# A change to a kernel

A Trainium2 kernel in raw Bass. Each change is traced through the code before it is run; then its result is given, and at the end why.

## The inputs

From the reference program:

~~~python
D_MODEL = 1024
BATCH = 1
SEQ = 128
DEPTH = 2
DEC_BATCH = 1
DEC_SEQ = 512
PAST_LEN = 128
GRID_W = 64
H_A = 4
D_A = 64
H_B = 4
D_B = 128
CONV_K = 5
CHUNK = 64
H_C = 4
D_C = 128
WIN_R = 8
WIN_C = 16
N_EXPERTS = 16
D_EXPERT = 1024
EC_FACTOR = 2
Q_BLOCK = 128
ROPE_BASE = 10000.0
EPS = 1e-6
NEG = -1e30
W_A = H_A * 2 * D_A
W_B = H_B * D_B
W_C = H_C * D_C
SPLIT_SIZES = (W_A, W_A, W_A,
               W_B, W_B, W_B, W_B,
               2 * H_B, 2 * H_B,
               W_C, W_C, W_C,
               D_MODEL, D_MODEL, D_MODEL)
D_IN = 3 * W_A + 4 * W_B + 4 * H_B + 3 * W_C + 3 * D_MODEL
kernel_name = 'hybrid_diffusion_prefix_trunk_step'
_drawn_inputs = setup_inputs
def setup_inputs(seed: int = 0) -> dict:
    key = jax.random.key(seed)
    keys = iter(jax.random.split(key, 40))
    def nrm(shape, scale):
        return jax.random.normal(next(keys), shape, jnp.float32) * scale
    D = D_MODEL
    dt = jnp.exp(jax.random.uniform(next(keys), (DEPTH, 2, H_B), jnp.float32, math.log(1e-3), math.log(1e-1)))
    return {
        'x_prompt': nrm((BATCH, SEQ, D), 1.0),
        'x_sample': nrm((DEC_BATCH, DEC_SEQ, D), 1.0),
        'c': nrm((DEC_BATCH, D), 1.0),
        'cache_diff_k': nrm((DEC_BATCH, DEPTH, PAST_LEN, H_A, 2 * D_A), 1.0),
        'cache_diff_v': nrm((DEC_BATCH, DEPTH, PAST_LEN, H_A, 2 * D_A), 1.0),
        'cache_na_k': nrm((DEC_BATCH, DEPTH, PAST_LEN, H_C, D_C), 1.0),
        'cache_na_v': nrm((DEC_BATCH, DEPTH, PAST_LEN, H_C, D_C), 1.0),
        'state_delta': nrm((DEC_BATCH, DEPTH, 2, H_B, D_B, D_B), 0.1),
        'c_ctx': nrm((D,), 1.0),
        'w_ada': nrm((DEPTH, D, 6 * D), 0.5 * D ** -0.5),
        'b_ada': nrm((DEPTH, 6 * D), 0.02),
        'g_norm1': 1.0 + nrm((DEPTH, D), 0.02),
        'g_norm2': 1.0 + nrm((DEPTH, D), 0.02),
        'w_in': nrm((DEPTH, D, D_IN), D ** -0.5),
        'conv_w': nrm((DEPTH, CONV_K, 3 * W_B), CONV_K ** -0.5),
        'a_log': jnp.log(jax.random.uniform(next(keys), (DEPTH, 2, H_B), jnp.float32, 1.0, 16.0)),
        'dt_bias': jnp.log(jnp.expm1(dt)),
        'g_onorm': 1.0 + nrm((DEPTH, D_B), 0.02),
        'lam_qk': nrm((DEPTH, 4, D_A), 0.1),
        'g_subln': 1.0 + nrm((DEPTH, 2 * D_A), 0.02),
        'rpb': nrm((DEPTH, H_C, 2 * WIN_R - 1, 2 * WIN_C - 1), 0.1),
        'w_br_a': nrm((DEPTH, W_A, D), W_A ** -0.5),
        'w_br_b': nrm((DEPTH, W_B, D), W_B ** -0.5),
        'w_br_c': nrm((DEPTH, W_C, D), W_C ** -0.5),
        'w_out': nrm((DEPTH, D, D), D ** -0.5),
        'w_router': nrm((DEPTH, D, N_EXPERTS), D ** -0.5),
        'w_e_gate': nrm((DEPTH, N_EXPERTS, D, D_EXPERT), D ** -0.5),
        'w_e_up': nrm((DEPTH, N_EXPERTS, D, D_EXPERT), D ** -0.5),
        'w_e_down': nrm((DEPTH, N_EXPERTS, D_EXPERT, D), D_EXPERT ** -0.5),
        'g_final': 1.0 + nrm((D,), 0.02),
    }
def setup_inputs(seed=0):
    import zlib
    import numpy as np
    out = dict(_drawn_inputs(seed))
    spreads = {}
    factors = {'cache_na_k': 3.719,
     'cache_na_v': 3.182,
     'state_delta': 3.342,
     'g_norm2': 6.615,
     'g_onorm': 8.0,
     'g_subln': 8.0,
     'rpb': 64.0,
     'g_final': 8.555}
    for name, (base, spread) in spreads.items():
        noise = np.random.default_rng([zlib.crc32(name.encode()), seed]).standard_normal(out[name].shape)
        drawn = base * np.exp(spread * noise) if base else spread * noise
        out[name] = __import__('jax').numpy.asarray(drawn.astype(out[name].dtype))
    for name, factor in factors.items():
        out[name] = (out[name] * factor).astype(out[name].dtype)
    return out
~~~

## The kernel

This version passes the check below. Parts that the changes do not touch are left out, as marked.

~~~python
import math
from contextlib import ExitStack
import numpy as np
# ... lines 4 to 9 stand in the diff
P = 128
D = 1024
KD = D // P
DEPTH = 2
TS, TP = 512, 128
T = TS + TP
NT = T // P
NTS = TS // P
H = 4
BR = H * P
NE, DE = 16, 1024
SLS = 2 * TS // NE
SLP = 2 * TP // NE
SL = SLS + SLP
NPAIR = NE // 2
SLOTP = 32
NPT = NE * SLOTP // P
GRID_W = 64
GROWS = TS // GRID_W
WIN_R, WIN_C = 8, 16
# ... lines 30 to 62 left out
for _e in range(NE + 1):
    if _e < NE:
        MOE += [(_e, "g0"), (_e, "g1")]
    if _e:
        MOE += [(_e - 1, "d0"), (_e - 1, "d1")]
    if _e < NE:
        MOE += [(_e, "u0"), (_e, "u1")]
MOE_AT = {_m: _q for _q, _m in enumerate(MOE)}
# ... lines 71 to 92 stand in the diff
def side_before(e):
    return sum(1 for s, w in SIDE if s != "rest" and s[0] < e)
assert PRE_CHUNKS % RING == 0 and NMOE % RING == 0
def moe_no(l, e, part):
# ... lines 97 to 108 left out
    return "moe_computed", l * NMOE + q - PRE_CHUNKS + 1
# ... lines 110 to 121 stand in the diff
    i, j = np.arange(P)[:, None], np.arange(P)[None, :]
    put("ident", np.eye(P))
    put("tri", np.concatenate([i >= j, i <= j], 1) * 1.0)
    put("strict", np.concatenate([i > j, i < j], 1) * 1.0)
# ... lines 126 to 134 left out
    t = np.arange(TS)
    pos = np.stack([t // GRID_W, t % GRID_W]).astype(np.float32)
    p = np.arange(P) % 64
    ang = (pos[p // 32, :] * inv[p % quarter][:, None]).astype(np.float32)
# ... lines 139 to 147 stand in the diff
NSTAGE = 9
# ... lines 149 to 165 left out
    at, left, out = iter(fill_units()), 0, {}
# ... lines 167 to 192 left out
        self.nc, self.ctx = nc, ctx
# ... lines 194 to 196 left out
class Chain:
    def __init__(self, eng, sem):
        self.eng, self.sem, self.n = eng, sem, 0
    def mark(self, ins):
        ins.then_inc(self.sem, 1)
        self.n += 1
    def wait(self):
        self.eng.wait_ge(self.sem, self.n)
    def link(self, ins):
        self.mark(ins)
        self.wait()
def build(nc, A, O):
    with ExitStack() as ctx:
        sig = Signals(nc, ctx)
        def sb(name, words):
            return ctx.enter_context(nc.sbuf_tensor(name, [P, words], F32))
# ... lines 213 to 215 left out
        cst = sb("cst", CSTW)
# ... lines 217 to 227 left out
        sc = sb("sc", 256)
        stat = sb("stat", 96)
        arena = sb("arena", 26880)
        def C(name):
            o, w = CST[name]
            return cst[:, o:o + w]
        ident = C("ident")
        def at(off, shape):
            n = int(np.prod(shape))
            v = arena[:, off:off + n]
            if len(shape) == 2:
                v = v.rearrange("p (a b) -> p a b", a=shape[0])
            if len(shape) == 3:
                v = v.rearrange("p (a b c) -> p a b c", a=shape[0], b=shape[1])
            return v
# ... lines 243 to 271 left out
        lstage = [[at(o + 512 * j, (512,)) for j in range(5)] for o in (5120, 7680)]
# ... lines 273 to 287 stand in the diff
        Ysc = [at(14848, (D,))] + [at(D * j, (D,)) for j in range(NPAIR - 1)]
        ST = hT[:, 0:7, :].rearrange("p k t -> p (k t)")[:, 0:NPAIR * TS].rearrange("p (j t) -> p j t", j=NPAIR)
        STP = hT[:, 7, 0:NPT * TP].rearrange("p (j t) -> p j t", j=NPT)
        xtok = at(0, (NT, D))
        crow = at(5120, (P,))
        ytok = at(0, (2, D))
        ps = [ctx.enter_context(nc.psum_tensor(f"unit{i}", [P, 512], F32)) for i in range(2)]
# ... lines 295 to 300 stand in the diff
        def h4(ap):
            return ap[:, :].rearrange("p (h c) -> p h c", h=H)
        def tile_t(t):
            return slice(t * P, (t + 1) * P)
# ... lines 305 to 309 left out
        gcum, glast, eg, egl, kds, bexp, gdif = [sc[:, 168 + 4 * i:172 + 4 * i] for i in range(7)]
        lamc = sc[:, 196:197]
        lam4 = sc[:, 197:201]
        mx, nm, rs, cf = [[stat[:, 16 * i + a:16 * i + b] for i in range(2)] for a, b in ((0, 4), (4, 6), (6, 10), (10, 12))]
# ... lines 314 to 320 stand in the diff
            def slot_free(c):
# ... lines 322 to 324 left out
            def load(c, src, words=4096, n=512):
                slot_free(c)
                sp.dma_start(ring[:, c % RING, 0:words].rearrange("p (k n) -> p k n", n=n), src)\
                    .then_inc(sig[f"chunk{c % RING}_loaded"], 16)
            for l in range(DEPTH):
# ... lines 330 to 342 left out
                def store_plan(q):
# ... lines 344 to 347 left out
                    for j in range(5):
                        n = stage_no(name, i, j)
                        sp.wait_ge(sig["unit_emptied"], unit_no(l, name, i, j) + 1)
                        if kind_of(name) == "tm":
                            dst = to[:, 512 * j:512 * j + 512]
                        elif j:
                            dst = to.rearrange("p (h t) -> p h t", h=H)[:, j - 1, 0:TS]
                        else:
                            dst = to.rearrange("p (h t) -> p h t", h=H)[:, :, TS:T]
                        src = stage[n % NSTAGE]
# ... lines 358 to 366 left out
                def store_late(i):
                    to = spill[l, len(SPILLED) + i].rearrange("p (h t) -> p h t", h=H)
                    for j in range(5):
                        sp.wait_ge(sig["late_emptied"], 5 * (2 * l + i) + j + 1)
                        src, dst = lstage[i][j], to[:, j - 1, 0:TS] if j else to[:, :, TS:T]
# ... lines 372 to 421 left out
                for q, (e, part) in enumerate(MOE):
                    w = A[dict(g="w_e_gate", u="w_e_up", d="w_e_down")[part[0]]][l, e].rearrange("(k p) n -> p k n", p=P)
                    half = int(part[1])
# ... lines 425 to 431 stand in the diff
                    .then_inc(sig["cond_loaded"], 16)
            for l in range(DEPTH):
                if l:
                    pool.wait_ge(sig["logits_rowed"], l)
                rows = [(V_BADA, 48, A["b_ada"][l].rearrange("(m p) -> m p", p=P)),
# ... lines 437 to 439 left out
                for r, n, src in rows:
                    pool.dma_start(vrow[r:r + n, :], src).then_inc(sig["vectors_loaded"], 16)
                for j in range(CONV):
                    pool.dma_start(vrow[V_CONV + 12 * j:V_CONV + 12 * j + 12, :],
                                   A["conv_w"][l, j].rearrange("(c p) -> c p", p=P)).then_inc(sig["vectors_loaded"], 16)
# ... lines 445 to 470 left out
                for i, (kk, vv) in enumerate((("cache_diff_k", "cache_diff_v"), ("cache_na_k", "cache_na_v"))):
                    pool.dma_start(ctok[i], A[kk][0, l]).then_inc(sig["cache_loaded"], 16)
                    pool.dma_start(cval[i], A[vv][0, l]).then_inc(sig["cache_loaded"], 16)
                pool.wait_ge(sig["rpb_padded"], 16 * (l + 1))
                for h in range(H):
# ... lines 476 to 478 left out
                    if h >= 2:
                        pool.wait_ge(sig["bias_used"], NTS * (l * H + h - 1))
                    off = (l * H + h) * (2 * WIN_R - 1) * GRID_W * RPW + GRID_W - 1
                    src = bass.AP(scr.tensor, off, [[RPW - 1, GRID_W], [GRID_W * RPW, 2 * WIN_R - 1], [1, GRID_W]])
                    for rr in range(2):
                        pool.dma_start(b[rr * GRID_W:(rr + 1) * GRID_W, rr:rr + 2 * WIN_R - 1, :], src)\
                            .then_inc(sig[f"bias{h % 2}_loaded"], 16)
                    pool.wait_ge(sig[f"bias{h % 2}_loaded"], 32 * (l * H // 2 + h // 2 + 1))
# ... lines 487 to 492 stand in the diff
            tr = nc.tensor.transpose
# ... lines 494 to 498 left out
            def chunk_in(c):
                pe.wait_ge(sig[f"chunk{c % RING}_loaded"], 16 * (c // RING + 1))
# ... lines 501 to 503 left out
            def project(l, name, i, src, kk=KD, wait=None):
                c = chunk_no(l, name, i)
                w = chunk_in(c)
                bank = begin(unit_no(l, name, i))
# ... lines 508 to 514 left out
                for m in range(4):
                    bank = begin(unit_no(l, name, i, 1 + m))
# ... lines 517 to 531 left out
            def fold(l, a):
# ... lines 533 to 536 left out
                    last = mm(W[5][:, 2 * m:2 * m + 2], adarow[a >= 4][:, tile_t(m)], C("fold"), start=True, stop=True)
# ... lines 538 to 549 left out
            def fill_rows(l, name, i):
                w = chunk_in(chunk_no(l, name, i))
                bank = begin(unit_no(l, name, i))
# ... lines 553 to 560 left out
                for m in range(4):
                    bank = begin(unit_no(l, name, i, 1 + m))
# ... lines 563 to 626 left out
            for l in range(DEPTH):
# ... lines 628 to 672 left out
                for i, (d, t) in enumerate(GROUPS):
# ... lines 674 to 733 left out
                    for s, cm in enumerate((c32, c64, c128)):
                        m = 3 * n + s
# ... lines 736 to 742 stand in the diff
                            last = mm(W[4][:, tile_t(h)], gD2[:, h, :], gD[:, h, :], start=True, stop=True)
# ... lines 744 to 750 stand in the diff
                        last = mm(W[1][:, tile_t(h)], gKB[:, h, :], gD[:, h, :], start=True, stop=True)
# ... lines 752 to 784 left out
                for br in range(2):
# ... lines 786 to 802 left out
                    def scores(i):
# ... lines 804 to 807 left out
                        if h < 0:
                            for g in range(H):
                                for c in range(comps):
                                    rows = slice(c * kd, (c + 1) * kd)
# ... lines 812 to 891 left out
                for half in range(2):
                    w = chunk_in(chunk_no(l, "wo", half))
                    bank = begin(unit_no(l, "wo", half))
# ... lines 895 to 899 left out
                    for m in range(4):
                        bank = begin(unit_no(l, "wo", half, 1 + m))
# ... lines 902 to 920 left out
                tr(W[4][0:NE, 0:TP], aff[:, NTS, :], ident).then_inc(sig["aff_turned"], 1)
                for t in range(NT):
                    for half in range(2):
                        n = 2 * NT * l + 2 * t + half
                        if n >= 2:
                            pe.wait_ge(sig["h2_copied"], n - 1)
# ... lines 927 to 961 stand in the diff
                                  start=j == PASSES[part][0], stop=j == PASSES[part][-1])
# ... lines 963 to 994 stand in the diff
                        .rearrange("p a b -> p (a b)").rearrange("p (k n) -> p k n", n=D)
                    kind, half = part[0], int(part[1])
                    big, low = dict(g=(ps[0], W[3]), u=(ps[1], W[4]), d=(W[2], W[5]))[kind]
                    if half == 0 and l * NE + e:
# ... lines 999 to 1002 left out
                        else:
                            pe.wait_ge(sig["left_copied"], l * NE + e)
# ... lines 1005 to 1017 stand in the diff
                                              start=k == 0, stop=k == KD - 1)
                                else:
                                    last = mm(low[SLOTP * c:SLOTP * c + SLOTP, 0:256], xp,
                                              w[:, kk, 256 * c:256 * c + 256], start=k == 0, stop=k == KD - 1)
                    last.then_inc(sig["moe_computed"], 1)
                def turn_hidden(e):
# ... lines 1024 to 1026 left out
                    side_free(side_before(e + 1))
                    for m in range(4):
                        tr(W[0][:, tile_t(m)], hid[:, tile_t(m)], ident)
# ... lines 1030 to 1035 stand in the diff
                    if e:
# ... lines 1037 to 1039 left out
                    if e:
                        expert_chunk(e - 1, "d0")
                        side_work((e, "d"))
                        expert_chunk(e - 1, "d1")
# ... lines 1044 to 1050 stand in the diff
                pe.wait_ge(sig["left_copied"], NE * (l + 1))
                pe.wait_ge(sig["right_copied"], NE * (l + 1))
                if l + 1 < DEPTH:
# ... lines 1054 to 1060 left out
                for k in range(KD):
                    if k >= 1:
                        pe.wait_ge(sig["x_added"], XADDS * (l + 1) - KD + k - 1)
# ... lines 1064 to 1082 left out
        def _(act):
            a_ = nc.scalar.activation
            ch = Chain(act, sig["act_chain"])
            eps = C("eps")
# ... lines 1087 to 1102 left out
            def fold(l, a):
# ... lines 1104 to 1143 left out
            for l in range(DEPTH):
# ... lines 1145 to 1170 left out
                for i, s in enumerate(("qb", "kb", "vb")):
                    if i == 2:
                        act.wait_ge(sig["conv_done"], 12 * l + H)
                    dst = pre[:, (i % 2) * H:(i % 2 + 1) * H, :]
# ... lines 1175 to 1216 left out
                for i, (d, t) in enumerate(GROUPS):
# ... lines 1218 to 1225 left out
                    a_(gLT, h4(W[0]), ACT.Copy).then_inc(sig["lt_ready"], 1)
# ... lines 1227 to 1229 left out
                    a_(gD2, h4(W[1]), ACT.Copy).then_inc(sig["powers_copied"], 1)
                    drain((i, 2))
                    act.wait_ge(sig["powers_computed"], 3 * n + 2)
                    a_(gD4, h4(W[1]), ACT.Copy).then_inc(sig["powers_copied"], 1)
                    drain((i, 3))
                    act.wait_ge(sig["powers_computed"], 3 * n + 3)
                    a_(gD2T, h4(W[1]), ACT.Copy).then_inc(sig["powers_copied"], 1)
                    drain((i, 4))
                    drain((i, 5))
                    act.wait_ge(sig["x3_turned"], n + 1)
# ... lines 1240 to 1246 stand in the diff
                    act.wait_ge(sig["w_computed"], n + 1)
                    a_(gDT, h4(W[1]), ACT.Copy, scale=-1.0).then_inc(sig["w_ready"], 1)
                    drain((i, 13))
                    act.wait_ge(sig["vnew_computed"], n + 1)
                    a_(gD4, h4(W[0]), ACT.Copy).then_inc(sig["vnew_ready"], 1)
# ... lines 1252 to 1259 left out
                a_(orms, orms, ACT.Sqrt, bias=eps, scale=1.0 / P).then_inc(sig["o_rooted"], 1)
# ... lines 1261 to 1369 left out
                def gate_units(name, i, j, half, v, gbase):
                    n = unit_no(l, name, i, j)
                    if half:
                        act.wait_ge(sig["x_added"], v)
                    bank = unit(n)
# ... lines 1375 to 1378 left out
                    for k in range(4):
                        emptied(a_(xtmp[:, k % 2, :], unit(n + 1 + k)[:, :], ACT.Copy,
                                   scale=mod[:, gbase + 4 * half + k, 0:1]))
                        act.wait_ge(sig["x_added"], v + 2 + k)
                        square(2 * l + 1, 4 * half + k)
                for half in range(2):
                    gate_units("wo", half, 0, half, XADDS * l + 5 * half, 16)
                root(2 * l + 1)
# ... lines 1387 to 1392 stand in the diff
                a_(aff, affs, ACT.Exp).then_inc(sig["logits_exp"], 1)
                for half in range(2 * NT):
                    n = 2 * NT * l + half
# ... lines 1396 to 1421 stand in the diff
                        act.wait_ge(sig["hid_turned"], l * NE + e)
# ... lines 1423 to 1429 left out
                def copy_left(e):
                    act.wait_ge(sig["moe_computed"], moe_no(l, e, "d1") + 1)
                    r, rp = SLS * (e % 2), SLOTP * (e % 4)
                    a_(Ysc[e // 2][r:r + SLS, 0:512], W[2][0:SLS, :], ACT.Copy)
                    for c in range(2):
# ... lines 1435 to 1451 stand in the diff
                t, half = n // 2, n % 2
                if t >= 2 and half == 0:
                    act.wait_ge(sig[f"y{t % 2}_stored"], 16 * (t // 2))
                a_(ytok[:, t % 2, 512 * half:512 * half + 512], W[2 + half][:, :], ACT.Copy).then_inc(sig["y_copied"], 1)
                if half:
                    act.wait_ge(sig["y_copied"], n + 1)
                    dst = O["y_sample"][0, tile_t(t), :] if t < NTS else O["y_prompt"][0]
                    act.dma_start(dst, ytok[:, t % 2, :]).then_inc(sig[f"y{t % 2}_stored"], 16)
            act.wait_ge(sig["y0_stored"], 16 * ((NT + 1) // 2))
            act.wait_ge(sig["y1_stored"], 16 * (NT // 2))
            act.wait_ge(sig["new_k_stored"], 32 * DEPTH)
            act.wait_ge(sig["new_v_stored"], 32 * DEPTH)
            act.wait_ge(sig["state_stored"], 32 * DEPTH)
            act.wait_ge(sig["rpb_padded"], 16 * DEPTH)
        @block.vector
        def _(dve):
            v_ = nc.vector
            ch = Chain(dve, sig["vec_chain"])
            TT, TSC, STT = v_.tensor_tensor, v_.tensor_scalar, v_.scalar_tensor_tensor
# ... lines 1471 to 1488 left out
            for l in range(DEPTH):
# ... lines 1490 to 1505 left out
                for i, s in enumerate(("qb", "kb", "vb")):
                    for h in range(H):
# ... lines 1508 to 1511 left out
                        src, dst = pre[:, (i % 2) * H + h, :], cvt[:, m % 2, :]
# ... lines 1513 to 1543 left out
                for i, (d, t) in enumerate(GROUPS):
# ... lines 1545 to 1578 left out
                    TT(gX, gX, h4(W[4]), ALU.add).then_inc(sig["inverse_added"], 1)
# ... lines 1580 to 1582 left out
                    TT(gX, gX, h4(W[2]), ALU.add).then_inc(sig["inverse_added"], 1)
# ... lines 1584 to 1586 left out
                    TT(gX, gX, h4(W[4]), ALU.add).then_inc(sig["inverse_added"], 1)
                    ch.link(TT(c128, gLT, heads(C("m128")), ALU.mult))
                    dve.wait_ge(sig["inverse_added"], 3 * n + 3)
# ... lines 1590 to 1596 stand in the diff
                            ch.wait()
# ... lines 1598 to 1760 left out
                def add_x(n, half):
                    dve.wait_ge(sig["unit_emptied"], n + 1)
                    x = xT[:, 4 * half:4 * half + 4, :]
                    TT(x[:, :, TS:T], x[:, :, TS:T], xtmpp, ALU.add).then_inc(sig["x_added"], 1)
                    for k in range(4):
                        dve.wait_ge(sig["unit_emptied"], n + 2 + k)
                        TT(x[:, k, 0:TS], x[:, k, 0:TS], xtmp[:, k % 2, :], ALU.add).then_inc(sig["x_added"], 1)
                dve.wait_ge(sig["x_moved"], 16 * (2 * l + 2))
                for half in range(2):
                    add_x(unit_no(l, "wo", half), half)
# ... lines 1771 to 1781 stand in the diff
                TT(aff, aff, sof.unsqueeze(2).to_broadcast([P, NT, NE]), ALU.mult).then_inc(sig["aff_ready"], 1)
# ... lines 1783 to 1809 stand in the diff
                    TT(hid, ps[1][:, :], hid, ALU.mult)
                    TT(hidp, W[4][:, 0:256], hidp, ALU.mult).then_inc(sig["hid_ready"], 1)
                def copy_right(e):
# ... lines 1813 to 1818 left out
                    last.then_inc(sig["right_copied"], 1)
                def add_scattered(n, bank, k):
                    dve.wait_ge(sig["scatter_computed"], (XADDS - 10) * l + n + 1)
                    if n >= KD:
                        dve.wait_ge(sig["x_added"], XADDS * l + 10 + (n - KD if n < 2 * KD else KD + k) + 1)
                    x = xT[:, k, 0:TS]
# ... lines 1825 to 1847 stand in the diff
                    keep_vectors(l + 1)
                for half in range(2):
                    dve.wait_ge(sig["scatter_computed"], (XADDS - 10) * l + 2 * KD + half + 1)
# ... lines 1851 to 1853 left out
                    last.then_inc(sig["x_added"], 1)
                for k in range(KD):
                    add_scattered(2 * KD + 2 + k, W[2 + 2 * (k % 2)], k)
                dve.wait_ge(sig["x_added"], XADDS * (l + 1))
# ... lines 1858 to 1861 left out
def kernel(**inputs):
# ... lines 1863 to 1865 left out
    arrays, A, O = {}, {}, {}
    for name, a in list(inputs.items()) + [("consts", constants())]:
        a = np.ascontiguousarray(a)
        arrays[f"in_{name}"] = a
        A[name] = nc.dram_tensor(f"in_{name}", a.shape, F32, kind="ExternalInput").ap()
    for name, shape in _OUTS:
        O[name] = nc.dram_tensor(f"out_{name}", shape, F32, kind="ExternalOutput").ap()
# ... lines 1873 to 1875 left out
~~~

## The check

Each version is built for the chip and then run in the instruction-level simulator with its race detector on. The run must end, and the outputs must be finite and agree with the reference within bounds. A version can fail by a data race, a semaphore race, a deadlock, NaN or inf, wrong values, a read of memory that it has not written, or a refusal by the build. The simulator fills memory that was never written with NaN and refuses most reads of bytes that still belong to an earlier tile.

## Change 1, to the kernel above

~~~diff
--- before.py
+++ after.py
@@ -4,6 +4,7 @@
 import concourse.bass as bass
 from concourse import mybir
 F32 = mybir.dt.float32
+U32 = mybir.dt.uint32
 ALU = mybir.AluOpType
 ACT = mybir.ActivationFunctionType
 AX = mybir.AxisListType.X
@@ -71,22 +72,17 @@
 NMOE = len(MOE)
 LAYER_CHUNKS = PRE_CHUNKS + NMOE
 FIRST_UNITS = KD + 2
-SIDE_SLOTS = [(_e, _w) for _e in range(NE + 1) for _w in "dmu" if (_e < NE if _w == "u" else _e)]
+SIDE_SLOTS = [(_e, _w) for _e in range(1, NE + 1) for _w in "dm"]
 PASSES = [range(0, 4), range(4, 6), range(6, 8)]
-SIDE_WORK = []
-for _k in range(KD):
-    SIDE_WORK += [("gather", 0, _k), ("spread", 0, _k)]
-SIDE_WORK += [("spread", 0, NPAIR + _g) for _g in range(NPT)]
-SIDE_WORK += [("scatter", _p, _k) for _p in range(2) for _k in range(KD)]
+SIDE_WORK = [("scatter", _p, _k) for _p in range(2) for _k in range(KD)]
 SIDE, _at = {}, 0
 for _w in SIDE_WORK:
-    _first = SIDE_SLOTS.index((2 * PASSES[_w[1]][-1] + 2, "u")) if _w[0] == "scatter" else 0
-    _at = max(_at, _first)
+    _at = max(_at, SIDE_SLOTS.index((2 * PASSES[_w[1]][-1] + 3, "d")))
     SIDE[SIDE_SLOTS[_at] if _at < len(SIDE_SLOTS) else "rest", _w] = _at
     _at += 1
 SIDE = [_s for _s in SIDE]
 SIDE_NO = {_w: _i for _i, (_s, _w) in enumerate(SIDE)}
-NGATHER = 3 * KD
+NROWS = 3
 XADDS = 10 + len(PASSES) * KD + 2
 def side_at(slot):
     return [w for s, w in SIDE if s == slot]
@@ -110,12 +106,12 @@
 CST = {}
 _at = 0
 for _n, _w in [("ident", P), ("tri", 2 * P), ("strict", 2 * P), ("blk16", P), ("m32", P), ("m64", P), ("m128", P),
-               ("negm", GRID_W), ("cos", TS), ("sin", TS), ("iota", SLS), ("pm64", 1), ("pm32", 1), ("eps", 1), ("fold", 2)]:
+               ("negm", GRID_W), ("cos", TS), ("sin", TS), ("eps", 1), ("fold", 2), ("iota", T)]:
     CST[_n] = (_at, _w)
     _at += _w
-CSTW = _at
+CSTW = CST["iota"][0]
 def constants():
-    c = np.zeros((P, CSTW), np.float32)
+    c = np.zeros((P, CSTW + T), np.float32)
     def put(name, a):
         o, w = CST[name]
         c[:, o:o + w] = a.reshape(P, w)
@@ -139,9 +135,7 @@
     sign = np.where((p // quarter) % 2 == 0, -1.0, 1.0)[:, None]
     put("cos", np.cos(ang))
     put("sin", np.sin(ang) * sign)
-    put("iota", np.broadcast_to(np.arange(SLS) + 1, (P, SLS)))
-    put("pm64", (np.arange(P) % SLS + 1)[:, None])
-    put("pm32", (np.arange(P) % SLOTP + 1)[:, None])
+    put("iota", np.broadcast_to(np.arange(T), (P, T)))
     put("eps", np.full((P, 1), EPS))
     put("fold", (np.arange(P)[:, None] % 32 == np.arange(2)[None, :]) * 1.0)
     return c
@@ -273,15 +267,15 @@
         gsig = [at(12800, (4, T)), at(17408, (4, T))]
         brs, brsp = at(15360, (2, TS)), at(16384, (H, TP))
         xtmp, xtmpp = at(0, (2, TS)), at(2 * TS, (H, TP))
-        XES, XEP = at(0, (NE, KD, SLS)), at(8192, (NE, KD, SLOTP))
+        XE = [at(20992 + KD * (SLS + SLOTP) * i, (KD, SLS + SLOTP)) for i in range(2)]
+        picked = [at(22528 + D * i, (D,)) for i in range(NROWS)]
         h2tok = at(15872, (NT, D))
-        oneh = at(20992, (NTS, NE * SLS))
-        onehp = at(25088, (NE * SLOTP,))
         aff = at(25600, (NT, NE))
         affs = at(25680, (NT, NE))
-        onesr, posm, affK = at(13824, (T,)), at(25600, (T,)), at(26240, (T,))
-        affT, msk = at(14464, (T,)), at(15104, (T,))
-        post = at(15744, (NT, NE))
+        affK, affT = at(26240, (T,)), at(14464, (T,))
+        best, slot = at(25760, (SL + 16,)), at(25856, (SL + 16,))
+        scol, pcol = at(25952, (2, NPAIR)), at(25968, (2, NPT))
+        iota = at(11264, (T,))
         hid, hidp = at(12288, (512,)), at(12800, (256,))
         hidT, hidTp = at(13056, (4, 2, SLS)), at(13568, (2, 4, SLOTP))
         YP = [at(13824, (D,))] + [at(8192 + D * g, (D,)) for g in range(NPT - 1)]
@@ -295,6 +289,7 @@
         W = [ctx.enter_context(nc.psum_tensor(f"work{i}", [P, 512], F32)) for i in range(6)]
         scr = nc.dram_tensor("rpb_scratch", [DEPTH, H * (2 * WIN_R - 1), GRID_W * (2 * GRID_W - 1)], F32).ap()
         spill = nc.dram_tensor("spill", [DEPTH, len(SPILLED) + len(LATE), P, H * T], F32).ap()
+        h2rows = [nc.dram_tensor(f"h2_rows{l}", [T, D], F32).ap() for l in range(DEPTH)]
         xspill = nc.dram_tensor("x_spill", [DEPTH, P, KD * T], F32).ap()
         RPW = 2 * GRID_W - 1
         rpt = vrow[0:H * (2 * WIN_R - 1), 0:RPW]
@@ -314,7 +309,8 @@
         mxp, nmp, rsp, cfp = [stat[:, 32 + 8 * i:40 + 8 * i] for i in range(4)]
         orms = sc[:, 220:240]
         sof = sc[:, 240:245]
-        top8 = sc[:, 248:256]
+        slotu = ctx.enter_context(nc.sbuf_tensor("slotu", [P, SL + NE], U32))
+        rank, token = slotu[0:NE, 0:SL], slotu[0:SL, SL:SL + NE]
         block = ctx.enter_context(nc.Block())
         @block.sync
         def _(sp):
@@ -425,7 +421,7 @@
                     load(l * LAYER_CHUNKS + PRE_CHUNKS + q, w[:, 4 * half:4 * half + 4, :], n=D)
         @block.gpsimd
         def _(pool):
-            pool.dma_start(cst[:, :], A["consts"]).then_inc(sig["consts_loaded"], 16)
+            pool.dma_start(cst[:, :], A["consts"][:, 0:CSTW]).then_inc(sig["consts_loaded"], 16)
             for i, n in enumerate(("c", "c_ctx", "g_final")):
                 src = A[n][0] if n == "c" else A[n]
                 pool.dma_start(crow[8 * i:8 * i + 8, :], src.rearrange("(k p) -> k p", p=P))\
@@ -487,6 +483,14 @@
                     b3 = b[:, 1:2 * WIN_R - 1, :]
                     pool.tensor_tensor(b3, b3, C("negm").unsqueeze(1).to_broadcast([P, 2 * WIN_R - 2, GRID_W]), ALU.add)\
                         .then_inc(sig["bias_ready"], 1)
+                pool.wait_ge(sig["h2_stored"], 16 * NT * (l + 1))
+                pool.wait_ge(sig["slots_ready"], 3 * l + 2)
+                for e in range(NE):
+                    if e >= NROWS:
+                        pool.wait_ge(sig["rows_turned"], l * NE + e - NROWS + 1)
+                    pool.indirect_dma_start(picked[e % NROWS][0:SL, :], None, h2rows[l],
+                                            bass.IndirectOffsetOnAxis(token[:, e:e + 1], 0))\
+                        .then_inc(sig[f"rows{e % NROWS}_loaded"], 16)
         @block.tensor
         def _(pe):
             mm = nc.tensor.matmul
@@ -736,7 +740,7 @@
                         pe.wait_ge(sig["s_ready"], m + 1)
                         for h in range(H):
                             last = mm(W[2][:, tile_t(h)], cm[:, h, :], gX[:, h, :], start=True, stop=True)
-                        last.then_inc(sig["ct_computed"], 1)
+                        last.then_inc(sig["merge_computed"], 1)
                         fill((i, 7 + 2 * s))
                         pe.wait_ge(sig["y_ready"], m + 1)
                         for h in range(H):
@@ -744,7 +748,7 @@
                         if s < 2:
                             for h in range(H):
                                 last = mm(W[1][:, tile_t(h)], gD[:, h, :], gD2[:, h, :], start=True, stop=True)
-                        last.then_inc(sig["tct_computed"], 1)
+                        last.then_inc(sig["merge_computed"], 1)
                         fill((i, 8 + 2 * s))
                     pe.wait_ge(sig["inverse_ready"], n + 1)
                     for h in range(H):
@@ -927,35 +931,26 @@
                         for k in range(4):
                             last = tr(W[1 + half][:, tile_t(k)], hT[:, 4 * half + k, tile_t(t)], ident)
                         last.then_inc(sig["h2_turned"], 1)
-                pe.wait_ge(sig["slots_ready"], l + 1)
-                for t in range(NT):
-                    last = tr(W[0][:, NE * t:NE * t + NE], posm[0:NE, tile_t(t)], ident[0:NE, 0:NE])
-                last.then_inc(sig["slots_turned"], 1)
+                pe.wait_ge(sig["slots_ready"], 3 * l + 1)
+                tr(W[0][0:SL, 0:NE], slot[0:NE, 0:SL], ident[0:NE, 0:NE]).then_inc(sig["slot_turned"], 1)
+                for i, src in enumerate((slot, best)):
+                    for c in range(2):
+                        mm(W[3][SLS * c:SLS * c + SLS, NE * i:NE * i + NE], src[0:NE, 0:SLS], ident[0:NE, 0:NE],
+                           start=True, stop=True)
+                    for c in range(4):
+                        last = mm(W[4][SLOTP * c:SLOTP * c + SLOTP, NE * i:NE * i + NE], src[0:NE, SLS:SLS + SLOTP],
+                                  ident[0:NE, 0:NE], start=True, stop=True)
+                last.then_inc(sig["slot_turned"], 1)
                 pe.wait_ge(sig["h2_copied"], 2 * NT * (l + 1))
-                def spread(j):
-                    n, e, cols = (SLS, 2 * j, slice(0, TS)) if j < NPAIR else (SLOTP, 4 * (j - NPAIR), slice(TS, T))
-                    for bank, src in ((W[0], posm), (W[1], affK)):
-                        for c in range(P // n):
-                            last = mm(bank[n * c:n * c + n, 0:cols.stop - cols.start],
-                                      ident[0:NE, e + c:e + c + 1].to_broadcast([NE, n]), src[0:NE, cols],
-                                      start=True, stop=True)
-                    last.then_inc(sig["spread_computed"], 1)
-                for i in range(2 * KD):
-                    n = NGATHER * l + i
-                    k, part = i // 2, i % 2
-                    wb = W[i % 4]
-                    if i >= 4:
-                        pe.wait_ge(sig["gathered"], n - 3)
-                    if i < 2:
-                        pe.wait_ge(sig["onehot_ready"], 3 * l + 1 + i)
-                    if part == 0:
-                        for t in range(NTS):
-                            last = mm(wb[:, :], h2tok[:, t, tile_t(k)], oneh[:, t, 0:512],
-                                      start=t == 0, stop=t == NTS - 1)
-                    else:
-                        last = mm(wb[:, :], h2tok[:, NTS, tile_t(k)], onehp, start=True, stop=True)
-                    last.then_inc(sig["gather_computed"], 1)
-                pe.wait_ge(sig["gathered"], NGATHER * l + 2 * KD)
+                pe.wait_ge(sig["slots_ready"], 3 * l + 2)
+                def turn_rows(e):
+                    b = e % NROWS
+                    pe.wait_ge(sig[f"rows{b}_loaded"], 16 * (l * len(range(b, NE, NROWS)) + e // NROWS + 1))
+                    side_free(side_before(e))
+                    n = SLS + SLOTP
+                    for k in range(KD):
+                        last = tr(W[k // 4][:, n * (k % 4):n * (k % 4) + n], picked[b][0:n, tile_t(k)], ident[0:n, 0:n])
+                    last.then_inc(sig["rows_turned"], 1)
                 def scatter(bank, part, k):
                     for j in PASSES[part]:
                         last = mm(bank[:, :], Ysc[j][:, tile_t(k)], ST[:, j, :],
@@ -963,32 +958,15 @@
                     last.then_inc(sig["scatter_computed"], 1)
                 def side_work(slot):
                     for name, part, k in side_at(slot):
-                        n = SIDE_NO[name, part, k]
-                        side_free(n)
-                        if name == "spread":
-                            spread(k)
-                        elif name == "gather":
-                            if k == 0:
-                                pe.wait_ge(sig["onehot_ready"], 3 * (l + 1))
-                            for t in range(NTS):
-                                last = mm(W[1][:, :], h2tok[:, t, tile_t(k)], oneh[:, t, 512:1024],
-                                          start=t == 0, stop=t == NTS - 1)
-                            last.then_inc(sig["gather_computed"], 1)
-                        else:
-                            e = 2 * PASSES[part][-1] + 2
-                            pe.wait_ge(sig["left_copied"], l * NE + e)
-                            pe.wait_ge(sig["right_copied"], l * NE + e)
-                            scatter(W[1], part, k)
+                        side_free(SIDE_NO[name, part, k])
+                        e = 2 * PASSES[part][-1] + 2
+                        pe.wait_ge(sig["left_copied"], l * NE + e)
+                        pe.wait_ge(sig["right_copied"], l * NE + e)
+                        pe.wait_ge(sig["slots_ready"], 3 * l + 3)
+                        scatter(W[1], part, k)
                 def side_free(n):
                     if n:
-                        kind = SIDE[n - 1][1][0]
-                        done = sum(1 for s, w in SIDE[:n] if w[0] == kind)
-                        if kind == "scatter":
-                            pe.wait_ge(sig["x_added"], XADDS * l + 10 + done)
-                        elif kind == "spread":
-                            pe.wait_ge(sig["spread_ready"], (NPAIR + NPT) * l + done)
-                        else:
-                            pe.wait_ge(sig["gathered"], NGATHER * l + 2 * KD + done)
+                        pe.wait_ge(sig["x_added"], XADDS * l + 10 + n)
                 def expert_chunk(e, part):
                     n = moe_no(l, e, part)
                     w = chunk_in(l * LAYER_CHUNKS + PRE_CHUNKS + MOE_AT[e, part])\
@@ -1005,13 +983,13 @@
                             pe.wait_ge(sig["right_copied"], l * NE + e)
                     if kind == "d" and half == 0:
                         pe.wait_ge(sig["hidT_ready"], l * NE + e + 1)
-                    if e == NE // 2 and kind == "g" and half == 0:
-                        pe.wait_ge(sig["gathered"], NGATHER * (l + 1))
+                    if kind == "g" and half == 0:
+                        pe.wait_ge(sig["xe_ready"], l * NE + e + 1)
                     for wide in ((True, False) if half == 0 else (False, True)):
                         for kk in range(4):
                             k = 4 * half + kk
-                            x = hidT[:, kk, half, :] if kind == "d" else XES[:, e, k, :]
-                            xp = hidTp[:, k % 2, k // 2, :] if kind == "d" else XEP[:, e, k, :]
+                            x = hidT[:, kk, half, :] if kind == "d" else XE[e % 2][:, k, 0:SLS]
+                            xp = hidTp[:, k % 2, k // 2, :] if kind == "d" else XE[e % 2][:, k, SLS:SLS + SLOTP]
                             for c in range(2 if wide else 4):
                                 if wide:
                                     last = mm(big[SLS * c:SLS * c + SLS, :], x, w[:, kk, 512 * c:512 * c + 512],
@@ -1030,6 +1008,7 @@
                     for m in range(2):
                         last = tr(W[1][:, tile_t(m)], hidp[:, tile_t(m)], ident)
                     last.then_inc(sig["hid_turned"], 1)
+                turn_rows(0)
                 for e in range(NE + 1):
                     if e < NE:
                         expert_chunk(e, "g0")
@@ -1044,7 +1023,8 @@
                         side_work((e, "m"))
                     if e < NE:
                         expert_chunk(e, "u0")
-                        side_work((e, "u"))
+                        if e + 1 < NE:
+                            turn_rows(e + 1)
                         expert_chunk(e, "u1")
                 side_work("rest")
                 side_free(len(SIDE))
@@ -1240,7 +1220,7 @@
                     a_(gD, h4(W[1]), ACT.Copy).then_inc(sig["s0_ready"], 1)
                     drain((i, 6))
                     for s in range(3):
-                        act.wait_ge(sig["ct_computed"], 3 * n + s + 1)
+                        act.wait_ge(sig["merge_computed"], 2 * (3 * n + s) + 1)
                         a_(gD2, h4(W[2]), ACT.Copy).then_inc(sig["y_ready"], 1)
                         drain((i, 7 + 2 * s))
                         drain((i, 8 + 2 * s))
@@ -1387,6 +1367,7 @@
                 shift(2 * l + 1, 24)
                 a_(stat[:, 95:96], eps, ACT.Exp)
                 act.wait_ge(sig["logits_rowed"], l + 1)
+                act.dma_start(iota, A["consts"][:, CSTW:CSTW + T]).then_inc(sig["iota_loaded"], 16)
                 a_(affT[0:NE, 0:TS], W[2][0:NE, :], ACT.Copy)
                 a_(affT[0:NE, TS:T], W[3][0:NE, 0:TP], ACT.Copy).then_inc(sig["logits_copied"], 1)
                 act.wait_ge(sig["logits_shifted"], l + 1)
@@ -1396,26 +1377,16 @@
                     act.wait_ge(sig["h2_turned"], n + 1)
                     a_(h2tok[:, half // 2, (half % 2) * 512:(half % 2) * 512 + 512], W[1 + half % 2][:, :], ACT.Copy)\
                         .then_inc(sig["h2_copied"], 1)
-                def keep_sample(n, bank, part, k):
-                    act.wait_ge(sig["gather_computed"], n + 1)
-                    a_(XES[:, 8 * part:8 * part + 8, k, :], bank[:, :].rearrange("p (e s) -> p e s", e=8), ACT.Copy)\
-                        .then_inc(sig["gathered"], 1)
-                for i in range(2 * KD):
-                    n = NGATHER * l + i
-                    if i % 2 == 0:
-                        keep_sample(n, W[i % 4], 0, i // 2)
-                    else:
-                        act.wait_ge(sig["gather_computed"], n + 1)
-                        a_(XEP[:, :, i // 2, :], W[i % 4][:, :].rearrange("p (e s) -> p e s", e=NE), ACT.Copy)\
-                            .then_inc(sig["gathered"], 1)
-                def side_copy(slot):
-                    for name, part, k in side_at(slot):
-                        if name == "gather":
-                            keep_sample(NGATHER * l + 2 * KD + k, W[1], 1, k)
-                        if name == "spread":
-                            act.wait_ge(sig["spread_computed"], (NPAIR + NPT) * l + k + 1)
-                            dst, w = (ST[:, k, :], TS) if k < NPAIR else (STP[:, k - NPAIR, :], TP)
-                            a_(dst, W[1][:, 0:w], ACT.Copy).then_inc(sig["spread_copied"], 1)
+                    if half % 2:
+                        act.wait_ge(sig["h2_copied"], n + 1)
+                        act.dma_start(h2rows[l][tile_t(half // 2), :], h2tok[:, half // 2, :])\
+                            .then_inc(sig["h2_stored"], 16)
+                def keep_rows(e):
+                    act.wait_ge(sig["rows_turned"], l * NE + e + 1)
+                    n = 4 * (SLS + SLOTP)
+                    a_(XE[e % 2][:, 0:4, :], W[0][:, 0:n].rearrange("p (k s) -> p k s", k=4), ACT.Copy)
+                    a_(XE[e % 2][:, 4:8, :], W[1][:, 0:n].rearrange("p (k s) -> p k s", k=4), ACT.Copy)\
+                        .then_inc(sig["xe_ready"], 1)
                 def gate_hidden(e):
                     act.wait_ge(sig["moe_computed"], moe_no(l, e, "g1") + 1)
                     if l * NE + e:
@@ -1435,17 +1406,16 @@
                         last = a_(YP[e // 4][rp:rp + SLOTP, 256 * c:256 * c + 256],
                                   W[5][SLOTP * c:SLOTP * c + SLOTP, 0:256], ACT.Copy)
                     last.then_inc(sig["left_copied"], 1)
+                keep_rows(0)
                 for e in range(NE + 1):
                     if e:
                         copy_turned(e - 1)
                     if e < NE:
                         gate_hidden(e)
                     if e:
-                        side_copy((e, "d"))
                         copy_left(e - 1)
-                        side_copy((e, "m"))
-                    if e < NE:
-                        side_copy((e, "u"))
+                    if e + 1 < NE:
+                        keep_rows(e + 1)
                 norm(l + 1)
             for n in range(2 * NT):
                 act.wait_ge(sig["y_turned"], n + 1)
@@ -1590,7 +1560,7 @@
                     dve.wait_ge(sig["s0_ready"], n + 1)
                     v_.tensor_copy(mx[0][:, 0:1], ident[:, 0:1]).then_inc(sig["s_ready"], 1)
                     for s in range(3):
-                        dve.wait_ge(sig["tct_computed"], 3 * n + s + 1)
+                        dve.wait_ge(sig["merge_computed"], 2 * (3 * n + s) + 2)
                         if s < 2:
                             ch.mark(TT(gX, gX, h4(W[1]), ALU.subtract))
                             TT(gD, gD, h4(W[4]), ALU.subtract).then_inc(sig["s_ready"], 1)
@@ -1771,11 +1741,15 @@
                 dve.wait_ge(sig["mod2_ready"], l + 1)
                 dve.wait_ge(sig["x_added"], XADDS * l + 10)
                 norm_scale(2 * l + 1, lambda k, g: amod[:, 1, k, g:g + 1])
-                ch.mark(v_.memset(onesr[0:NE, :], 1.0))
+                for b in range(2):
+                    ch.mark(v_.memset(picked[b][SLS:SLS + SLOTP, :], 0.0))
+                ch.mark(v_.memset(best[0:NE, SL:SL + 16], 0.0))
+                ch.link(v_.memset(slot[0:NE, SL:SL + 16], 0.0))
                 dve.wait_ge(sig["logits_computed"], l + 1)
                 lg = W[0][:, 0:NT * NE].rearrange("p (t e) -> p t e", t=NT)
                 ch.link(v_.tensor_reduce(sof, lg, AX, ALU.max))
                 TT(affs, lg, sof.unsqueeze(2).to_broadcast([P, NT, NE]), ALU.subtract).then_inc(sig["logits_shifted"], 1)
+                ch.mark(v_.memset(picked[2][SLS:SLS + SLOTP, :], 0.0))
                 dve.wait_ge(sig["logits_exp"], l + 1)
                 ch.link(v_.tensor_reduce(sof, aff, AX, ALU.add))
                 ch.link(v_.reciprocal(sof, sof))
@@ -1783,27 +1757,34 @@
                 dve.wait_ge(sig["aff_turned"], l + 1)
                 ch.mark(v_.tensor_copy(affK[0:NE, 0:TS], W[3][0:NE, :]))
                 ch.link(v_.tensor_copy(affK[0:NE, TS:T], W[4][0:NE, 0:TP]))
-                for cols, n in ((slice(0, TS), SLS), (slice(TS, T), SLP)):
+                for cols, n, at0 in ((slice(0, TS), SLS, 0), (slice(TS, T), SLP, SLS)):
                     for i in range(n // 8):
                         src = affT if i else affK
-                        ch.link(v_.max(top8[0:NE, :], src[0:NE, cols]))
-                        ch.link(v_.match_replace(affT[0:NE, cols], top8[0:NE, :], src[0:NE, cols], -1.0))
-                ch.link(TSC(msk[0:NE, :], affT[0:NE, :], 0.0, None, ALU.is_lt))
-                for cols in (slice(0, TS), slice(TS, T)):
-                    ch.link(v_.tensor_tensor_scan(posm[0:NE, cols], onesr[0:NE, cols], msk[0:NE, cols], 0.0,
-                                                  ALU.mult, ALU.add))
-                TT(posm[0:NE, :], posm[0:NE, :], msk[0:NE, :], ALU.mult).then_inc(sig["slots_ready"], 1)
-                dve.wait_ge(sig["slots_turned"], l + 1)
-                ch.link(v_.tensor_copy(post, W[0][:, 0:NT * NE].rearrange("p (t e) -> p t e", t=NT)))
-                def one_hot(dst, t, e0, n, w):
-                    return TT(dst.rearrange("p (e s) -> p e s", e=n), C("iota")[:, 0:w].unsqueeze(1).to_broadcast([P, n, w]),
-                              post[:, t, e0:e0 + n].unsqueeze(2).to_broadcast([P, n, w]), ALU.is_equal)
-                for half in range(2):
-                    for t in range(NTS):
-                        last = one_hot(oneh[:, t, 512 * half:512 * half + 512], t, 8 * half, 8, SLS)
-                    last.then_inc(sig["onehot_ready"], 1)
-                    if half == 0:
-                        one_hot(onehp, NTS, 0, NE, SLOTP).then_inc(sig["onehot_ready"], 1)
+                        top8, at8 = best[0:NE, at0 + 8 * i:at0 + 8 * i + 8], rank[:, at0 + 8 * i:at0 + 8 * i + 8]
+                        ch.link(v_.max(top8, src[0:NE, cols]))
+                        ch.link(v_.max_index(at8, top8, src[0:NE, cols]))
+                        if i + 1 < n // 8:
+                            ch.link(v_.match_replace(affT[0:NE, cols], top8, src[0:NE, cols], -1.0))
+                v_.tensor_copy(slot[0:NE, 0:SLS], rank[:, 0:SLS])
+                TSC(slot[0:NE, SLS:SL], rank[:, SLS:SL], float(TS), None, ALU.add).then_inc(sig["slots_ready"], 1)
+                dve.wait_ge(sig["slot_turned"], 2 * l + 1)
+                v_.tensor_copy(token, W[0][0:SL, 0:NE]).then_inc(sig["slots_ready"], 1)
+                dve.wait_ge(sig["slot_turned"], 2 * l + 2)
+                for c in range(2):
+                    r = slice(SLS * c, SLS * c + SLS)
+                    ch.mark(v_.tensor_copy(scol[r], W[3][r, 0:2 * NE].rearrange("p (v j c) -> p v j c", v=2, c=2)[:, :, :, c]))
+                for c in range(4):
+                    r = slice(SLOTP * c, SLOTP * c + SLOTP)
+                    ch.mark(v_.tensor_copy(pcol[r], W[4][r, 0:2 * NE].rearrange("p (v g c) -> p v g c", v=2, c=4)[:, :, :, c]))
+                ch.wait()
+                dve.wait_ge(sig["iota_loaded"], 16 * (l + 1))
+                dve.wait_ge(sig["h2_copied"], 2 * NT * (l + 1))
+                for j in range(NPAIR):
+                    TSC(ST[:, j, :], iota[:, 0:TS], scol[:, 0, j:j + 1], scol[:, 1, j:j + 1], ALU.is_equal, ALU.mult)
+                for g in range(NPT):
+                    last = TSC(STP[:, g, :], iota[:, TS:T], pcol[:, 0, g:g + 1], pcol[:, 1, g:g + 1],
+                               ALU.is_equal, ALU.mult)
+                last.then_inc(sig["slots_ready"], 1)
                 def gate_up(e):
                     dve.wait_ge(sig["moe_computed"], moe_no(l, e, "u1") + 1)
                     dve.wait_ge(sig["hid_gated"], l * NE + e + 1)
@@ -1825,23 +1806,13 @@
                     STT(x, bank[:, :], mod[:, 40 + k, 0:1], x, ALU.mult, ALU.add).then_inc(sig["x_added"], 1)
                 def side_add(slot):
                     for name, part, k in side_at(slot):
-                        if name == "scatter":
-                            add_scattered(KD * part + k, W[1], k)
-                        if name == "spread":
-                            dve.wait_ge(sig["spread_copied"], (NPAIR + NPT) * l + k + 1)
-                            if k < NPAIR:
-                                last = STT(ST[:, k, :], W[0][:, :], C("pm64"), ST[:, k, :], ALU.is_equal, ALU.mult)
-                            else:
-                                last = STT(STP[:, k - NPAIR, :], W[0][:, 0:TP], C("pm32"), STP[:, k - NPAIR, :],
-                                           ALU.is_equal, ALU.mult)
-                            last.then_inc(sig["spread_ready"], 1)
+                        add_scattered(KD * part + k, W[1], k)
                 for e in range(NE + 1):
                     if e:
                         side_add((e, "d"))
                         copy_right(e - 1)
                         side_add((e, "m"))
                     if e < NE:
-                        side_add((e, "u"))
                         gate_up(e)
                 side_add("rest")
                 if l + 1 < DEPTH:
~~~

### Trace

1. Hunks in order.
 - U32 added.
 - SIDE keeps only scatters; slots (e,"d"),(e,"m") for e=1..16; NROWS=3.
 - CST drops pm64/pm32; iota (width T) goes last, CSTW excludes it.
 - Arena: XE double buffer, picked[3], best, slot, scol, pcol, iota; oneh, XES, XEP, posm, msk go.
 - h2rows in DRAM; slotu U32 tensor with views rank and token.
 - Pool: consts slice, plus 16 indirect gathers per layer.
 - PE: ct/tct merged into merge_computed; slot transposes into W[0], W[3], W[4]; turn_rows into W[0], W[1]; side_work and side_free cut down; xe_ready wait; XE operands.
 - ACT: merge wait, iota DMA, h2_stored DMAs, keep_rows.
 - DVE: memsets, max_index, token, scol, pcol, ST and STP built from iota.

2. Constants. SLS=64, SLP=16, SL=80, SLOTP=32, NPAIR=8, NPT=4, T=640. The host array has CSTW+640 columns, Pool loads 0:CSTW, and ACT loads CSTW:CSTW+640 into the arena. `C("iota")` had its printed use in one_hot, which is removed. Closed.

3. Arena. XE takes 20992..22528 (2 x 768), picked 22528..25600, aff 25600, affs 25680..25760, best 25760..25856, slot 25856..25952, scol to 25968, pcol to 25976, affK 26240..26880. iota is 11264..11904, past YP's end at 11264 and before hid at 12288. h2tok ends at 20992. The new live buffers do not overlap. affT 14464..15104 overlaps YP[0] and Ysc[0], but its last read precedes `slots_ready`, which every expert result follows. Which earlier buffers held 11264 or 22528 is in omitted lines. slotu adds 96 words and cst loses 66, so growth is 120 bytes.

4. merge_computed. PE increments twice per s: odd count 2(3n+s)+1 for ACT, even 2(3n+s)+2 for DVE. For n=0: 1,2,3,4,5,6. Both come from PE in program order, and ACT waits for 1 and DVE for 2. Closed.

5. Selection. For samples, i=0 reads affK and i=1..7 read affT after match_replace, with no replace after i=7. The prompt has i=0,1, and indices are relative to column 512, hence `float(TS)` added. The scan yields 64+16 indices. Each link waits before the next op reads best or rank. The values stay under 2^24, so the fp32 conversion is exact. Pad columns 80:96 of slot and best are memset to 0, so pad slots carry weight 0 and never equal iota 512..639. Closed.

6. Token path. PE transposes slot into W[0][0:80,0:16] after slots_ready 3l+1. DVE waits slot_turned 2l+1, writes token, and increments to 3l+2. Pool waits 3l+2 and h2_stored 80(l+1), the full count of five DMAs. Each row DMA is issued after `act.wait_ge(sig["h2_copied"], n + 1)`. Token is U32 [80,1] per expert, every row written. Closed.

7. picked. Rows 80..95 are never gathered. DVE zeroes rows 64..95 of all three before slots_ready 3l+2, and the gather then overwrites 64..79. The transpose of 96 rows reads written bytes. Reuse: gather e=3 waits rows_turned l*16+1. The last, e=15, waits count 13, which is e=12's turn, also buffer 0. Closed.

8. XE and W[0]/W[1]. keep_rows(e+1) follows copy_left(e-1), which waits d1 of e-1, so XE[(e+1)%2] is no longer read. turn_rows(e+1) writes W[0], W[1] after `hidT_ready` for e-1 was waited at d0. turn_hidden(e) comes after g0(e+1), which waits xe_ready l*16+e+2, so keep_rows has read the banks. Scatters in W[1]: `side_free(side_before(e))` called for e+1 covers (e,"m"). Closed.

9. Side slots. Pass 0 starts at (9,"d"), eight slots to (12,"m"); pass 1 runs from (13,"d") to (16,"m"). Needed left_copied 8 and 12 precede. DVE adds in the same order, and turn_rows(10) waits for adds that come before gate_up(9). No cycle. ST is waited through slots_ready 3l+3 before the scatter.

10. W[3] and W[4] readers. PE writes slot and weight transposes there and increments slot_turned to 2l+2. DVE reads `W[3][r, 0:2 * NE]` into scol and `W[4][r, 0:2 * NE]` into pcol, then needs iota_loaded and h2_copied, and only after ST and STP increments slots_ready to 3l+3. What stops PE from overwriting these banks? The next writer of W[3] is `g=(ps[0], W[3])`: expert_chunk(0,"g0") writes low after its wide part. The next writer of W[4] is u0.

11. Waits on PE between slot_turned 2l+2 and g0 of expert 0, l=0:
 - h2_copied 10, from ACT;
 - `pe.wait_ge(sig["slots_ready"], 3 * l + 2)`, set by the token copy, which is issued on DVE before the scol copies;
 - rows0_loaded 16, from Pool's gather, which itself waits slots_ready 2 and h2_stored;
 - side_free(0), nothing;
 - chunk_in, a ring load;
 - xe_ready 1, from ACT's keep_rows(0), which waits rows_turned 1.
 The guarded block needs `half == 0 and l * NE + e`, which is 0 here, so it adds none. None of these carries an increment issued by DVE after the scol copies. Could the ring load carry one? The SP code is not altered, and slots_ready 3, the only new DVE increment following those copies, is waited only in side_work from (9,"d") on.

12. Is the order implied by time alone? The gather's latency makes the copies likely to finish first, but no semaphore says so. DVE may still be in its six small copies while PE goes on to g0. The PE write and DVE read share bank W[3] and its quadrants. The Trainium skill's PSUM page says engines do not order each other and that PSUM is to be semaphore-guarded per bank and quadrant. For W[4], u0 of expert 0 follows g0, g1 and waits nothing further from DVE: gate_up(0) comes after u1. The same gap exists.

13. Was this guarded before? The old W[0] slot copy fed onehot_ready, which PE waited on before gathering, so the old PSUM readers were behind a wait. The replacement moved the final increment to 3l+3 and PE waits only 3l+2 before the experts. The suspicion stands.

14. Weighing. Shapes, indices, pads and reuse of picked, XE and W[0]/W[1] hold. The fault is the missing order between DVE's scol/pcol reads of W[3]/W[4] and PE's first gate and up matmuls of expert 0, in layer 0 already. The absent ordering holds on every schedule, whatever the real timing, so a race detector should report it before any value is compared. Deadlock and refusal have no support in the printed lines. The forecast is a data race in PSUM.

Verdict before the run: it fails with a data race (chance of passing: 12 in 100).

### Result

The version failed with a data race.

~~~text
PsumBankConflict: PSUM bank conflict (core 0): PE WRITE(work3) and the earlier DVE READ(work3) both use PSUM bank 5, partitions 0-31, and nothing orders them: the earlier instruction is DVE instruction #1009 and engine PE is only synchronized with DVE instructions through #1008.
Prior Instruction I-19592 : DVE TensorCopy wait:S[slot_turned]>=2 out=[dt.float32@arena_set+25952:[[26880, 64], [1, 16]]] in=[dt.float32@work3_set:[[512, 64], [2, 16]]]  update:S[vec_chain]++1
Current Instruction I-5011 :  PE Matmult out=[dt.float32@work3_set:[[512, 32], [1, 256]]] in=[dt.float32@ring_set:[[12288, 128], [1, 256]], dt.float32@arena_set+21056:[[26880, 128], [1, 32]]] start_tensor_calc=True stop_tensor_calc=False tile_size=(128, 32) tile_position=(0, 0) 
~~~

## Trying a fix

Step 12 found it, with the waits listed in step 11: DVE #1009 is the first `scol` copy from `work3`, PE knows DVE through #1008, and the Matmult into `work3` is `g0`'s narrow product from `XE[0]` (20992+64=21056). A wait before expert 0 must cover the `scol` and `pcol` reads.

~~~diff
--- before.py
+++ after.py
@@ -1010,4 +1010,5 @@
                     last.then_inc(sig["hid_turned"], 1)
                 turn_rows(0)
+                pe.wait_ge(sig["slots_ready"], 3 * l + 3)
                 for e in range(NE + 1):
                     if e < NE:
~~~

DVE raises `slots_ready` to 3l+3 only after `ch.wait()` has covered every `scol` and `pcol` copy, so both W[3] and W[4] are free before `g0`. Its inputs, `iota_loaded` and `h2_copied`, come from ACT work ahead of `keep_rows(0)`, and `slot_turned` precedes the wait on PE, so no cycle appears. The chief risk is a second fault in the rearranged arena, whose earlier users are partly left out. Chance of passing: 79 in 100.

The patched version passed the check.

The run confirms that waiting for `slots_ready` 3l+3 before expert 0 orders the `scol` reads, and it bears out the absence of a cycle; it was not run on a chip. The wait covers `W[4]` too, which no run tested alone. It cures the fault with more order than needed: the overlap of `g0` with the twelve `ST` and `STP` builds is given up. The same wait in `side_work` is now redundant.

## Why change 1 failed

The deciding rule, from the Trainium skill's PSUM page and the message, is that two engines on one bank and quadrant need a semaphore between them. Before the change DVE read the turned slots from `W[0]`, and PE waited for `onehot_ready`, raised after that read, before it went on. On a chip an overlap in time would raise `PSUM_COLLISION` and spoil the read (not run).

The trace in hindsight. Steps 10 to 12 decided it. One clause of step 8 is false at one trip: "turn_hidden(e) comes after g0(e+1)" fails for e=15, since no g0(16) exists; there g0(15) has already waited for `xe_ready` l*16+16. The place of `turn_hidden` and the ring's `slot_free` waits in step 11 rested on left-out lines; the message settles that no hidden wait orders the `W[3]` pair. The `W[4]` pair of step 12 has the same printed gap but was not reported; in the patched version the one wait stands before the next writers of both banks.

To carry over. When a change parks values in a PSUM bank for another engine, find the next writer of the bank's quadrants that it fills and check that this writer is ordered after the last read, directly or through other engines, by an increment on that read or on a later compute instruction or drain of the reading engine. An increment that the reading engine issued before the read does not order it.
